# A change to a kernel

A Trainium2 kernel in raw Bass. Each change is traced through the code before it is run; then its result is given, and at the end why.

## The inputs

From the reference program:

~~~python
D_MODEL = 1024
BATCH = 1
SEQ = 512
DEPTH = 2
DEC_BATCH = 1
DEC_SEQ = 512
PAST_LEN = 128
MLA_HEADS = 8
MLA_NOPE = 64
MLA_ROPE = 32
MLA_V = 64
Q_LORA = 256
KV_LORA = 128
ROPE_THETA = 10000.0
Q_BLOCK = 128
GDN_HEADS = 8
GDN_DK = 64
GDN_DV = 64
CONV_WIDTH = 3
CHUNK = 64
D_FF = -(-8 * D_MODEL // (3 * 256)) * 256
NORM_EPS = 1e-6
MIX_WIDTH = MLA_HEADS * MLA_V + GDN_HEADS * GDN_DV
QKV_CH = GDN_HEADS * (2 * GDN_DK + GDN_DV)
IN_SPLITS = (Q_LORA, KV_LORA, MLA_ROPE, QKV_CH, GDN_HEADS * GDN_DV, 2 * GDN_HEADS, 2 * GDN_HEADS)
IN_COLS = sum(IN_SPLITS)
IN_SPLIT_POINTS = tuple(int(v) for v in np.cumsum(IN_SPLITS)[:-1])
kernel_name = "hymba_mla_gdn_bidir_encoder"
_drawn_inputs = setup_inputs
def setup_inputs(seed: int = 0) -> dict:
    key = jax.random.key(seed)
    ks = jax.random.split(key, 20)
    f32 = jnp.float32
    def w(k, shape, fan_in):
        return jax.random.normal(k, shape, f32) * (fan_in ** -0.5)
    def gain(k, shape):
        return 1.0 + 0.02 * jax.random.normal(k, shape, f32)
    dt = jnp.exp(jax.random.uniform(ks[12], (DEPTH, 2, GDN_HEADS), f32, math.log(1e-3), math.log(1e-1)))
    return {
        "x_prompt": jax.random.normal(ks[0], (BATCH, SEQ, D_MODEL), f32),
        "x_sample": jax.random.normal(ks[1], (DEC_BATCH, DEC_SEQ, D_MODEL), f32),
        "norm_attn": gain(ks[2], (DEPTH, D_MODEL)),
        "w_in": w(ks[3], (DEPTH, D_MODEL, IN_COLS), D_MODEL),
        "q_norm": gain(ks[4], (DEPTH, Q_LORA)),
        "w_q_up": w(ks[5], (DEPTH, Q_LORA, MLA_HEADS * (MLA_NOPE + MLA_ROPE)), Q_LORA),
        "kv_norm": gain(ks[6], (DEPTH, KV_LORA)),
        "w_kv_up": w(ks[7], (DEPTH, KV_LORA, MLA_HEADS * (MLA_NOPE + MLA_V)), KV_LORA),
        "conv_w": w(ks[8], (DEPTH, CONV_WIDTH, QKV_CH), CONV_WIDTH),
        "a_log": jnp.log(jax.random.uniform(ks[9], (DEPTH, 2, GDN_HEADS), f32, 1.0, 16.0)),
        "dt_bias": dt + jnp.log(-jnp.expm1(-dt)),
        "gdn_norm": gain(ks[10], (DEPTH, GDN_DV)),
        "w_out": w(ks[11], (DEPTH, MIX_WIDTH, D_MODEL), MIX_WIDTH),
        "norm_ffn": gain(ks[13], (DEPTH, D_MODEL)),
        "w_gate": w(ks[14], (DEPTH, D_MODEL, D_FF), D_MODEL),
        "w_up": w(ks[15], (DEPTH, D_MODEL, D_FF), D_MODEL),
        "w_down": w(ks[16], (DEPTH, D_FF, D_MODEL), D_FF),
        "norm_final": gain(ks[17], (D_MODEL,)),
    }
def setup_inputs(seed=0):
    import zlib
    import numpy as np
    out = dict(_drawn_inputs(seed))
    spreads = {}
    factors = {'q_norm': 8.0, 'kv_norm': 8.0, 'gdn_norm': 3.859, 'norm_ffn': 2.701, 'norm_final': 2.867}
    for name, (base, spread) in spreads.items():
        noise = np.random.default_rng([zlib.crc32(name.encode()), seed]).standard_normal(out[name].shape)
        drawn = base * np.exp(spread * noise) if base else spread * noise
        out[name] = __import__('jax').numpy.asarray(drawn.astype(out[name].dtype))
    for name, factor in factors.items():
        out[name] = (out[name] * factor).astype(out[name].dtype)
    return out
~~~

## The kernel

This version passes the check below. Parts that the changes do not touch are left out, as marked.

~~~python
from contextlib import ExitStack
import numpy as np
import concourse.bass as bass
from concourse import mybir
F32 = mybir.dt.float32
F32R = mybir.dt.float32r
ALU = mybir.AluOpType
ACT = mybir.ActivationFunctionType
AX_X = mybir.AxisListType.X
P = 128
D = 1024
KD = D // P
S = 512
NSEQ = 2
DEPTH = 2
HEADS = 8
NOPE, ROPE, DV = 64, 32, 64
QK = NOPE + ROPE
Q_LORA, KV_LORA = 256, 128
FF = 2816
NF = FF // P
EPS = 1e-6
ATT_SCALE = float(QK) ** -0.5
CH = 64
NCH = S // CH
PAIRS = HEADS // 2
# ... lines 27 to 30 left out
W_IN, W_Q, W_KV, W_OUT, W_GU, W_DOWN = 20, 2, 2, KD, 2 * NF, 3 * KD
B_Q = W_IN
B_KV = B_Q + W_Q
B_OUT = B_KV + W_KV
B_GU = B_OUT + W_OUT
B_DOWN = B_GU + W_GU
BLOCKS = B_DOWN + W_DOWN
BW = KD * P
T_Q = W_IN
T_KN = T_Q + HEADS
T_V = T_KN + HEADS
T_OUT = T_V + S // P
T_GU = T_OUT + KD
T_DOWN = T_GU + 2 * NF
TILES = T_DOWN + KD
# ... lines 46 to 54 stand in the diff
def constants():
    t = np.arange(CH)
    cols, at = [], {}
    def add(name, m):
        full = np.zeros((P, m.shape[1]), np.float32)
# ... lines 60 to 89 left out
    pos = np.arange(S, dtype=np.float32)
# ... lines 91 to 99 left out
def build(nc, xT, w_in, w_q, w_kv, w_out, w_gu, w_down, par, gfin, const, out):
    _, at = constants()
    with ExitStack() as ctx:
        base = 17536
        total = (229344 - base) // 4
        pos = 0
        def take(name, shape, dt=F32):
            nonlocal pos
            n = int(np.prod(shape[1:]))
            assert pos + n <= total, (name, pos + n, total)
            t = nc.alloc_sbuf_tensor_at(name, shape, dt, offset=base + 4 * pos)
            pos += (n + 7) // 8 * 8
            return t
# ... lines 113 to 120 left out
        PAR = take("PAR", [P, NPAR])
        GFIN = take("GFIN", [P, KD])
        NEGA = take("NEGA", [P, 1])
        stat = take("stat", [P, 4, 4])
        sq = take("sq", [P, 2, S])
        rstd = take("rstd", [P, S])
        tmp = take("tmp", [P, 2, S])
        region = pos
        PRJ = take("PRJ", [P, W_IN, S])
        O = PRJ[:, 0:4, :]
# ... lines 131 to 136 stand in the diff
        VS = take("VS", [P, 2, S // P, DV])
        here, pos = pos, h_at + PAIRS * S
        RT = take("RT", [P, 2, S])
        pos = here
        pos = work
        PEXP = take("PEXP", [P, 2, S])
        PT = take("PT", [P, S // P, S])
        pos = work
# ... lines 145 to 150 stand in the diff
            g["r"] = take(f"r{d}", [P, BD])
            g["dtm"], g["db"] = g["r"][:, 0:SW], g["r"][:, SW:]
            g["ssc"] = take(f"ssc{d}", [P, BD])
            g["wk"], g["mt"] = g["ssc"][:, 0:SW], g["ssc"][:, SW:]
            g["rr"] = take(f"rr{d}", [P, 2 * SW])
            g["dte"] = take(f"dte{d}", [P, 2 * SW])
            g["kq"] = take(f"kq{d}", [P, PAIRS, 2, CH])
# ... lines 158 to 161 left out
            here, pos = pos, h_at + (d * KD + PAIRS) * S
            for n in ("kc", "vc", "kbe", "st"):
                g[n] = take(f"{n}{d}", [P, BD])
            pos = here
# ... lines 166 to 168 left out
        pos = region
# ... lines 170 to 172 left out
        def c(name, rows=slice(0, P)):
            a, n = at[name]
            return C[rows, a:a + n]
# ... lines 176 to 189 left out
        bank = [ctx.enter_context(nc.psum_tensor(f"bank{i}", [P, S], F32)) for i in range(8)]
        ss_bank = bank[7]
        def sem(name):
            return ctx.enter_context(nc.semaphore(name))
        const_loaded, x_loaded, par_loaded = sem("const_loaded"), sem("x_loaded"), sem("par_loaded")
        out_written = [sem("out_written0"), sem("out_written1")]
        w_loaded = [sem("w_loaded0"), sem("w_loaded1")]
        w_hi, w_lo, down_part = sem("w_hi_ready"), sem("w_lo_ready"), sem("down_part_used")
        sq_ready, sq_used, ln_ready, rstd_ready = (
            sem("sq_ready"), sem("sq_used"), sem("ln_ready"), sem("rstd_ready"))
        tmp_ready, hi_ready, lo_ready = sem("tmp_ready"), sem("hi_ready"), sem("lo_ready")
        tile_ready = sem("tile_ready")
        tile_free = [sem("tile_free0"), sem("tile_free1")]
        conv_step, silu_ready = sem("conv_step"), sem("silu_ready")
        krope_parts, krope_ready = sem("krope_parts"), sem("krope_ready")
        qrope_parts, qrope_ready = sem("qrope_parts"), sem("qrope_ready")
        head_staged = sem("head_staged")
        sc_ready, max_ready, bias_ready, exp_ready, rsum_ready, prob_ready = (
            sem("scores_ready"), sem("max_ready"), sem("bias_ready"), sem("exp_ready"), sem("rsum_ready"),
            sem("prob_ready"))
        pt_psum, pt_ready, yhi_ready, ylo_ready = (
            sem("pt_psum_ready"), sem("pt_ready"), sem("yhi_ready"),
            sem("ylo_ready"))
# ... lines 213 to 218 stand in the diff
                   "mt_at nat_psum kv masked b1_psum y_psum y_ready z_psum zt_psum t_ready tt_ready ks_psum r_ready vn_psum "
                   "vn_ready su_psum o_psum scaled state_new o_added").split()
        gs = [{n: sem(f"{n}{d}") for n in per_dir} for d in range(2)]
        B = [bank[0:3] + bank[6:7], bank[3:6] + bank[7:8]]
        def wait_x(e, it, half):
            for b in range(2):
                e.wait_ge(tile_free[b], it * (TILES // 2) + (half * (T_GU // 2) + 1))
        def wait_tile_out(e, it, t):
            e.wait_ge(tile_free[t % 2], it * (TILES // 2) + (t // 2 + 2))
        def alone(e):
            e.sem_inc(idle[str(e.engine)], 1)
        block = ctx.enter_context(nc.Block())
        @block.sync
        def _(e):
# ... lines 233 to 239 left out
            with e.Fori(0, DEPTH) as L, e.Fori(0, NSEQ) as s:
                it = L * NSEQ + s
                wait_x(e, it, 0)
                e.dma_start(PAR[:, :], par[bass.ds(L, 1), :, :].rearrange("o p n -> p (o n)")).then_inc(par_loaded, 16)
                def load(b, slot, src, width):
                    e.wait_ge(w_lo, it * BLOCKS + (b + 1))
                    e.dma_start(Wraw[:, slot, 0:width], src).then_inc(w_loaded[slot], 16)
# ... lines 247 to 266 left out
            for s in range(NSEQ):
                for k in range(KD):
                    e.wait_ge(fin_ready, s * KD + k + 1)
                    e.dma_start(out[s, k], tmp[:, k % 2, :]).then_inc(out_written[k % 2], 16)
            for slot in range(2):
                e.wait_ge(out_written[slot], 16 * NSEQ * KD // 2)
        @block.scalar
        def _(e):
            e.wait_ge(const_loaded, 32)
            e.wait_ge(x_loaded, 16 * NSEQ)
            def square(inp, q0, k):
                e.wait_ge(sq_used, q0 + (k + 1 + (k == 0)))
                alone(e)
                e.activation(sq[:, k % 2, :], inp, ACT.Square).then_inc(sq_ready, 1)
            def root(n0, n, q0, k, width):
                e.wait_ge(sq_used, q0 + (k + 2))
                e.activation(rstd[:, :], ss_bank[:, :], ACT.Ln, scale=1.0 / width, bias=c("eps"))\
                    .then_inc(ln_ready, 1)
                e.wait_ge(ln_ready, n0 + (n + 2))
                e.activation(rstd[:, :], rstd[:, :], ACT.Exp, scale=-0.5).then_inc(rstd_ready, 1)
            with e.Fori(0, DEPTH) as L, e.Fori(0, NSEQ) as s:
                it = e.snap(L * NSEQ + s)
                n0, q0, l0, m0 = it * SUMS, it * SQUARES, it * SPLITS, it * TMPS
                b0, t0 = it * BLOCKS, it * TILES
                def split_w(b, slot, width, used):
                    e.wait_ge(w_loaded[slot], b0 * 8 + ((b - slot) * 8 + 16))
                    if used is not None:
                        e.wait_ge(used[0], used[1])
                    e.activation(Whi[:, slot, 0:width], Wraw[:, slot, 0:width], ACT.Copy).then_inc(w_hi, 1)
                def after_tile(t):
                    return tile_ready, t0 + (t + 1)
                def split_tmp(l, dst):
                    e.wait_ge(tmp_ready, m0 + (l + 1))
                    e.activation(dst, tmp[:, l % 2, :], ACT.Copy).then_inc(hi_ready, 1)
                wait_x(e, it, 0)
                for b in range(2):
                    split_w(b, b, BW, None)
                for k in range(KD):
                    square(x_tile(s, k), q0, k)
                root(n0, 0, q0, KD, D)
                for k in range(KD):
                    split_tmp(k, H_hi[:, k, :])
                for t in range(W_IN):
                    b = t + 2
                    split_w(b, b % 2, BW, after_tile(t))
                    if PT_Q <= t < PT_Z:
                        wait_tile_out(e, it, t)
# ... lines 314 to 330 stand in the diff
                split_w(B_KV, 0, S, after_tile(T_Q + 3))
                split_w(B_KV + 1, 1, S, after_tile(T_Q + 7))
                split_w(B_OUT, 0, BW, after_tile(T_KN + 7))
                for t in range(T_V, T_V + S // P):
                    e.wait_ge(tile_ready, t0 + (t + 1))
                    e.activation(V[:, t - T_V, :], bank[t % 2][:, :], ACT.Copy).then_inc(tile_free[t % 2], 1)
                split_w(B_OUT + 1, 1, BW, after_tile(T_V + 3))
                with e.Fori(0, PAIRS) as hp:
                    for odd in range(2):
# ... lines 340 to 345 left out
                        for j in range(4):
# ... lines 347 to 349 left out
                            e.activation(PEXP[:, j % 2, :], bank[2 + j % 2][:, :], ACT.Exp, bias=stat[:, j, 1:2],
                                         scale=ATT_SCALE, accum_out=stat[:, j, 2:3]).then_inc(exp_ready, 1)
# ... lines 352 to 354 left out
                    e.wait_ge(pv_done[1], it * PAIRS + hp + 2)
                    alone(e)
                    e.activation(tile_of(H_hi, hp), bank[6][:, :], ACT.Copy).then_inc(yhi_ready, 1)
                e.wait_ge(par_loaded, it * 16 + 16)
                e.wait_ge(g_zero, it + 1)
                e.activation(G2[0:16, 0, :], PRJ[0:16, PT_MISC, :], ACT.Abs, bias=PAR[0:16, C_DT:C_DT + 1])\
# ... lines 361 to 377 stand in the diff
                e.wait_ge(gt_ready, it + 1)
                e.wait_ge(l2_ready, it * 8 + 8)
                def chunk_of(d, n):
                    return (NCH - 1) - n if d else n
                def stage_cols(d, n):
                    for to, fr in ((4, 8), (12, 0)):
                        e.activation(gdn[d]["col"][:, to:to + 4],
                                     GT[:, bass.ds(chunk_of(d, n), 1), fr + d * 4:fr + d * 4 + 4]
                                     .rearrange("p o g -> p (o g)"), ACT.Copy).then_inc(gs[d]["staged"], 1)
                def stage_kq(d, n):
                    for i, t in enumerate((PT_K, PT_Q)):
                        e.activation(gdn[d]["kq"][:, :, i, :], PRJ[:, t:t + PAIRS, bass.ds(chunk_of(d, n) * CH, CH)],
                                     ACT.Copy)
                def stage_diagonal(d, n, nm, t):
# ... lines 392 to 395 left out
                    cp.then_inc(gs[d]["kv_staged"], 1)
                def decays(st):
                    for d in range(2):
                        g, q = gdn[d], gs[d]
                        e.wait_ge(q["decay_psum"], st + 1)
                        e.activation(g["dte"][:, :], B[d][3][:, :], ACT.Exp).then_inc(q["decay_exp"], 1)
                        e.wait_ge(q["beta_psum"], st + 1)
                        e.activation(g["col"][:, 0:4], B[d][1][:, SW:SW + 4], ACT.Exp)
                        e.activation(g["col"][:, 8:12], B[d][1][:, SW + 4:SW + 8], ACT.Exp).then_inc(q["cols_exp"], 1)
# ... lines 405 to 433 left out
                for d in range(2):
                    g, q = gdn[d], gs[d]
                    e.wait_ge(q["o_added"], it * NCH + 1)
                    e.wait_ge(q["state_new"], it * (NCH + 1) + 1)
                    alone(e)
                    stage_cols(d, 0)
                for d in range(2):
                    stage_kq(d, 0)
                    stage_diagonal(d, 0, "kc", PT_K)
                    stage_diagonal(d, 0, "vc", PT_V)
                decays(it * NCH)
# ... lines 445 to 457 stand in the diff
                    for j in range(2):
                        split_w(i + (B_OUT + 2 + j), j, BW, after_tile(i + (T_OUT + j)))
                wait_x(e, it, 1)
                for k in range(KD):
                    square(x_tile(s, k), q0, Q_FFN + k)
                root(n0, N_FFN, q0, Q_FFN + KD, D)
                for k in range(KD):
                    split_tmp(L_FFN + k, H_hi[:, k, :])
                def gate_up(f, last):
                    for j in range(2):
                        fj = f + j
                        for m in range(2):
# ... lines 470 to 473 left out
                            if m == 0:
                                e.activation(SG[:, j, :], bank[0][:, :], ACT.Silu).then_inc(tile_free[0], 1)
                        e.wait_ge(tile_free[1], it * (TILES // 2) + (fj + (T_GU // 2 + 2)))
                        alone(e)
                        e.activation(tile_of(A_hi, fj) if not last else A_hi[:, fj, :],
                                     tmp[:, (L_A + j) % 2, :], ACT.Copy).then_inc(hi_ready, 1)
# ... lines 480 to 504 left out
            for s in range(NSEQ):
                q0 = DEPTH * NSEQ * SQUARES + s * KD
# ... lines 507 to 512 left out
        def _(e):
            e.wait_ge(const_loaded, 32)
            with e.Fori(0, DEPTH) as L, e.Fori(0, NSEQ) as s:
                it = e.snap(L * NSEQ + s)
                l0, b0, t0 = it * SPLITS, it * BLOCKS, it * TILES
                def low_w(b, slot, width):
                    e.wait_ge(w_hi, b0 + (b + 1))
                    e.tensor_tensor(Wlo[:, slot, 0:width], Wraw[:, slot, 0:width],
                                    Whi[:, slot, 0:width].bitcast(F32), ALU.subtract).then_inc(w_lo, 1)
                def low_tmp(l, parity, dst, hi):
                    e.wait_ge(hi_ready, l0 + (l + 1))
                    e.tensor_tensor(dst, tmp[:, parity, :], hi.bitcast(F32), ALU.subtract).then_inc(lo_ready, 1)
                for b in range(2):
# ... lines 526 to 537 stand in the diff
                    low_w(B_OUT + b, b, BW)
                wait_tile_out(e, it, T_V + 2)
                wait_tile_out(e, it, T_V + 3)
                e.wait_ge(qrope_ready, it * HEADS + HEADS)
                alone(e)
                with e.Fori(0, PAIRS) as hp:
                    for odd in range(2):
                        e.wait_ge(pv_done[odd], it * PAIRS + hp + 1)
                        alone(e)
                        e.tensor_copy(RT[0:QK, odd, :], tile_of(QH, hp * 2 + odd, slice(0, QK))).then_inc(head_staged, 1)
                        e.tensor_copy(VS[:, odd, :, :], V[:, :, bass.ds((hp * 2 + odd) * DV, DV)])\
                            .then_inc(head_staged, 1)
                e.wait_ge(ylo_ready, it * PAIRS + PAIRS + 1)
                alone(e)
                e.memset(G[0:48, :], 0.0).then_inc(g_zero, 1)
                e.wait_ge(gate_step, it * 5 + 5)
                e.wait_ge(decay_step, it * 3 + 3)
                alone(e)
                e.memset(O, 0.0).then_inc(o_zero, 1)
                for d in range(2):
                    for n in ("kc", "vc", "st"):
                        ms = e.memset(gdn[d][n][:, :], 0.0)
                    ms.then_inc(gs[d]["state_new"], 1)
                def decay_rhs(st):
                    for d in range(2):
                        g, q = gdn[d], gs[d]
                        e.wait_ge(q["staged"], st * 2 + 2)
                        e.tensor_tensor(pairs(g["rr"][:, 0:SW]), spread(g["col"][:, 12:16], PAIRS),
                                        each(c(f"upto{d}")), ALU.mult).then_inc(q["decay_rhs"], 1)
                        e.tensor_tensor(pairs(g["rr"][:, SW:]), spread(g["col"][:, 4:8], PAIRS),
                                        each(c("eye_pair")), ALU.mult).then_inc(q["decay_rhs"], 1)
                def step(n, last):
                    st = e.snap(it * NCH + n)
                    for l in range(LEVELS):
                        for d in range(2):
# ... lines 573 to 580 left out
                            e.tensor_tensor(halves(g["ml"][:, l % 2, :]), twice(g["mt"]),
                                            join.to_broadcast([P, PAIRS, 2, CH]), ALU.mult).then_inc(q["masked"], 1)
                    for d in range(2):
# ... lines 584 to 588 left out
                        e.tensor_tensor(pairs(g["ssc"][:, :]), pairs(g["st"][:, :]),
                                        spread(g["col"][:, 8:12], PAIRS, P), ALU.mult).then_inc(q["scaled"], 1)
# ... lines 591 to 620 left out
                with e.Fori(1, KD // 2) as half:
                    j = half * 2
                    for jj in range(2):
                        for r in range(3):
                            low_w(j * 3 + (B_DOWN + 3 * jj + r), (3 * jj + r) % 2, DOWN_K[r] * P)
        @block.vector
        def _(e):
            e.wait_ge(const_loaded, 32)
            e.wait_ge(x_loaded, 16 * NSEQ)
            with e.Fori(0, DEPTH) as L, e.Fori(0, NSEQ) as s:
                it = e.snap(L * NSEQ + s)
# ... lines 632 to 641 stand in the diff
                for k in range(KD):
                    normalise(x_tile(s, k), PAR[:, C_NA + k:C_NA + k + 1], 0, k)
                for t in range(PT_Z):
                    e.wait_ge(tile_ready, t0 + (t + 1))
                    pb, free = bank[t % 2], tile_free[t % 2]
                    if t < PT_Q:
                        e.tensor_copy(PRJ[:, t, :], pb[:, :]).then_inc(free, 1)
                        continue
                    w = [PAR[:, C_CONV + 3 * (t - PT_Q) + i:C_CONV + 3 * (t - PT_Q) + i + 1] for i in range(3)]
                    y = PRJ[:, t, :]
                    e.tensor_scalar(y, pb[:, :], w[1], None, ALU.mult).then_inc(conv_step, 1)
                    e.wait_ge(conv_step, it * 24 + (2 * (t - PT_Q) + 1))
                    e.scalar_tensor_tensor(y[:, 1:S], pb[:, 0:S - 1], w[0], y[:, 1:S], ALU.mult, ALU.add)\
                        .then_inc(conv_step, 1)
# ... lines 656 to 664 stand in the diff
                    .then_inc(krope_parts, 1)
                e.wait_ge(krope_parts, it * 3 + 2)
                e.tensor_tensor(r0, r0, r1, ALU.add).then_inc(krope_parts, 1)
                e.wait_ge(krope_ready, it + 1)
                for h in range(HEADS):
                    t = T_Q + h
                    pb = bank[t % 2]
                    e.wait_ge(tile_ready, t0 + (t + 1))
                    if h:
                        e.wait_ge(qrope_ready, it * HEADS + h)
                    e.tensor_tensor(r0, pb[64:96, :], c("rope", slice(64, 96)), ALU.mult).then_inc(qrope_parts, 1)
                    e.tensor_tensor(r1, pb[96:128, :], c("rope", slice(96, 128)), ALU.mult).then_inc(qrope_parts, 1)
                    e.tensor_copy(QH[0:64, h, :], pb[0:64, :]).then_inc(tile_free[t % 2], 1)
                    e.wait_ge(qrope_parts, it * 16 + (2 * h + 2))
                    e.tensor_tensor(QH[64:96, h, :], r0, r1, ALU.add).then_inc(qrope_ready, 1)
                for h in range(HEADS):
                    t = T_KN + h
                    e.wait_ge(tile_ready, t0 + (t + 1))
                    e.tensor_copy(KH[0:64, h, :], bank[t % 2][0:64, :]).then_inc(tile_free[t % 2], 1)
                with e.Fori(0, PAIRS) as hp:
                    for odd in range(2):
                        h4 = (it * HEADS + hp * 2 + odd) * 4
                        def maximum(j):
# ... lines 688 to 691 left out
                            e.tensor_scalar(stat[:, j, 1:2], stat[:, j, 0:1], -ATT_SCALE, None, ALU.mult)\
                                .then_inc(bias_ready, 1)
                        maximum(0)
                        for j in range(4):
                            if j < 3:
                                maximum(j + 1)
                            e.wait_ge(exp_ready, h4 + (j + 1))
                            e.reciprocal(stat[:, j, 3:4], stat[:, j, 2:3]).then_inc(rsum_ready, 1)
                            e.wait_ge(rsum_ready, h4 + (j + 1))
                            e.tensor_scalar(PEXP[:, j % 2, :], PEXP[:, j % 2, :], stat[:, j, 3:4], None, ALU.mult)\
                                .then_inc(prob_ready, 1)
# ... lines 703 to 712 stand in the diff
                e.tensor_scalar(G[0:16, :], G2[0:16, 1, :], NEGA[0:16, 0:1], -1.0, ALU.mult, ALU.mult)\
# ... lines 714 to 721 stand in the diff
                        g, q = gdn[d], gs[d]
                        e.wait_ge(q["decay_exp"], st + 1)
                        e.tensor_tensor(pairs(g["dtm"]), pairs(g["dte"][:, 0:SW]), each(c(f"upto{d}")), ALU.mult)\
                            .then_inc(q["dtm"], 1)
                    for d in range(2):
                        g, q = gdn[d], gs[d]
                        e.wait_ge(q["cols_exp"], st + 1)
                        e.wait_ge(q["dtm"], st + 1)
                        e.tensor_tensor(g["db"], g["dtm"], B[d][1][:, 0:SW], ALU.mult).then_inc(q["db"], 1)
                def step(n, last):
                    st = e.snap(it * NCH + n)
                    chunk = [n, (NCH - 1) - n]
                    for d in range(2):
                        g, q = gdn[d], gs[d]
                        e.wait_ge(q["state_new"], st + it + 1)
                        e.tensor_tensor(g["wk"], g["dte"][:, SW:], B[d][1][:, 0:SW], ALU.mult).then_inc(q["db"], 1)
# ... lines 738 to 788 left out
                    for d in range(2):
# ... lines 790 to 794 left out
                        e.wait_ge(gs[1 - d]["o_added"], st + (1 + d))
                        alone(e)
                        oc = O[:, :, bass.ds(chunk[d] * CH, CH)]
                        e.tensor_tensor(oc, oc, pairs(B[d][0][:, 0:SW]), ALU.add).then_inc(q["o_added"], 1)
                decays(it * NCH)
                e.wait_ge(o_zero, it + 1)
                alone(e)
# ... lines 802 to 810 stand in the diff
                    if t == 0:
                        wait_tile_out(e, it, W_IN - 2)
                        wait_tile_out(e, it, W_IN - 1)
                    e.tensor_tensor(tmp[:, (L_Y + t) % 2, :], O[:, t, :], PRJ[:, PT_Z + t, :], ALU.mult)\
                        .then_inc(tmp_ready, 1)
                def residual(t, b, k):
                    e.wait_ge(tile_ready, t0 + t + 1)
                    xt = X[:, bass.ds(s, 1), bass.ds(k, 1), :].rearrange("p o k t -> p (o k t)")
                    e.tensor_tensor(xt, xt, bank[b][:, :], ALU.add).then_inc(tile_free[b], 1)
                with e.Fori(0, KD // 2) as half:
# ... lines 821 to 826 left out
                with e.Fori(0, NF // 2) as half:
                    f = half * 2
                    for j in range(2):
                        e.wait_ge(tile_ready, t0 + ((f + j) * 2 + (T_GU + 2)))
                        e.wait_ge(tile_free[0], it * (TILES // 2) + (f + j + (T_GU // 2 + 2)))
                        tmp_free(f + (L_A + j))
                        e.tensor_tensor(tmp[:, (L_A + j) % 2, :], SG[:, j, :], bank[1][:, :], ALU.mult)\
                            .then_inc(tile_free[1], 1)
# ... lines 835 to 839 left out
            for s in range(NSEQ):
                for k in range(KD):
                    n = s * KD + k
                    e.wait_ge(rstd_ready, DEPTH * NSEQ * SUMS + s + 1)
                    if n == 0:
                        e.wait_ge(lo_ready, DEPTH * NSEQ * SPLITS + 2)
                    if n >= 2:
                        e.wait_ge(out_written[k % 2], 16 * (n // 2))
                    e.scalar_tensor_tensor(tmp[:, k % 2, :], X[:, s, k, :], GFIN[:, k:k + 1], rstd[:, :],
                                           ALU.mult, ALU.mult).then_inc(fin_ready, 1)
        @block.tensor
        def _(e):
            e.wait_ge(const_loaded, 32)
            def sum_squares(ones, n_idx, q_idx, k, slot, first, last):
                e.wait_ge(sq_ready, q_idx + (k + 1))
                if first:
                    e.wait_ge(ln_ready, n_idx + 1)
                e.matmul(ss_bank[:, :], ones, sq[:, slot, :], start=first, stop=last).then_inc(sq_used, 1)
            with e.Fori(0, DEPTH) as L, e.Fori(0, NSEQ) as s:
                it = e.snap(L * NSEQ + s)
                n0, q0, l0 = it * SUMS, it * SQUARES, it * SPLITS
                b0, t0 = it * BLOCKS, it * TILES
                def bank_free(t, b):
                    e.wait_ge(tile_free[b], it * (TILES // 2) + ((t - b) // 2 + 1))
                def weights(b):
                    e.wait_ge(w_lo, b0 + (b + 3))
                def three(out_, w, a, first, last):
                    e.matmul(out_, w[0], a[0], start=first, stop=False)
                    e.matmul(out_, w[0], a[1], start=False, stop=False)
# ... lines 869 to 891 stand in the diff
                    if h % PAIRS == 0:
                        weights(B_Q + slot)
                    bank_free(t, t % 2)
                    for k in range(2):
                        mm = three(bank[t % 2][:, :], w_part(slot, k * S + (h % PAIRS) * P, P),
                                   (QN_hi[:, k, :], QN_lo[:, k, :]), k == 0, k == 1)
                    mm.then_inc(tile_ready, 1)
                weights(B_KV)
                for h in range(HEADS):
                    t = T_KN + h
                    bank_free(t, t % 2)
                    three(bank[t % 2][0:64, :], w_part(0, h * NOPE, NOPE), (QN_hi[:, 2, :], QN_lo[:, 2, :]),
                          True, True).then_inc(tile_ready, 1)
                weights(B_KV + 1)
                for k in range(S // P):
# ... lines 907 to 910 left out
                    three(bank[t % 2][:, :], lat, wv, True, True).then_inc(tile_ready, 1)
# ... lines 912 to 915 left out
                with e.Fori(0, PAIRS) as hp:
                    for odd in range(2):
# ... lines 918 to 926 left out
                        def turn(j):
# ... lines 928 to 930 left out
                            for k in range(4):
                                mm = e.transpose(bank[4 + j % 2][:, k * P:(k + 1) * P],
                                                 PEXP[:, j % 2, k * P:(k + 1) * P], c("eye"))
                            mm.then_inc(pt_psum, 1)
# ... lines 935 to 940 left out
                        e.wait_ge(pt_ready, h4 + 4)
                        if not odd:
                            e.wait_ge(ylo_ready, it * PAIRS + hp + 1)
                        for k in range(4):
# ... lines 945 to 950 stand in the diff
                for n in range(NCH):
                    for p in range(2):
# ... lines 953 to 960 stand in the diff
                        rr = rhs[:, p * w:(p + 1) * w] if rhs.shape[1] > w else rhs
                        mm = e.matmul(dst[:, p * w:(p + 1) * w], lhs[:, p * P:(p + 1) * P], rr,
                                      start=start, stop=stop)
                    return mm
                def decays(st):
                    for d in range(2):
                        g, q = gdn[d], gs[d]
                        e.wait_ge(q["decay_rhs"], st * 2 + 2)
                        alone(e)
# ... lines 970 to 978 left out
                def step(n, last):
# ... lines 980 to 987 left out
                    for d in range(2):
                        g, q = gdn[d], gs[d]
                        e.wait_ge(q["o_added"], st + 1)
# ... lines 991 to 1030 left out
                    if not last:
                        for d in range(2):
                            e.wait_ge(gs[d]["mt_at"], st * 2 + 2)
                        decays(st + 1)
                    for d in range(2):
# ... lines 1036 to 1041 left out
                        for p in range(PAIRS):
                            w = slice(p * P, (p + 1) * P)
                            t = slice(p * CH, (p + 1) * CH)
                            e.matmul(B[d][0][:, t], g["st"][:, w], g["qg"][:, t], start=True, stop=False)
                            mm = e.matmul(B[d][0][:, t], g["vn"][:, w], g["at"][:, t], start=False, stop=True)
                        mm.then_inc(q["o_psum"], 1)
                decays(it * NCH)
                for d in range(2):
                    betas(d)
# ... lines 1051 to 1075 stand in the diff
                    for j in range(2):
                        e.wait_ge(tile_free[j], it * (TILES // 2) + (i + (T_DOWN // 2 + 1)))
                        k0 = 0
                        for r, nk in enumerate(DOWN_K):
                            weights(i * 6 + (B_DOWN + 3 * j + r))
                            for k in range(nk):
                                mm = three(bank[j][:, :], w_part((3 * j + r) % 2, k * P, P),
                                           (A_hi[:, k0 + k, :], A_lo[:, k0 + k, :]), k0 + k == 0, k0 + k == NF - 1)
                            mm.then_inc(tile_ready if r == 2 else down_part, 1)
                            k0 += nk
            for s in range(NSEQ):
                n0, q0 = DEPTH * NSEQ * SUMS + s, DEPTH * NSEQ * SQUARES + s * KD
# ... lines 1088 to 1134 left out
~~~

## The check

Each version is built for the chip and then run in the instruction-level simulator with its race detector on. The run must end, and the outputs must be finite and agree with the reference within bounds. A version can fail by a data race, a semaphore race, a deadlock, NaN or inf, wrong values, a read of memory that it has not written, or a refusal by the build. The simulator fills memory that was never written with NaN and refuses most reads of bytes that still belong to an earlier tile.

## Change 1, to the kernel above

~~~diff
--- before.py
+++ after.py
@@ -46,9 +46,10 @@
 L_LAT, L_Y, L_FFN, L_A = KD, KD + 3, KD + 7, 2 * KD + 7
 SPLITS = L_A + NF
 TMPS = L_A
-N_LAT, N_L2, N_Y, N_FFN, SUMS = 1, 3, 11, 15, 16
-Q_LAT, Q_L2, Q_Y, Q_FFN, SQUARES = KD, KD + 3, KD + 11, KD + 15, 2 * KD + 15
+N_FFN, SUMS = 1, 2
+Q_FFN, SQUARES = KD, 2 * KD
 PT_QLAT, PT_KVLAT, PT_MISC, PT_Q, PT_K, PT_V, PT_Z = 0, 2, 3, 4, 8, 12, 16
+LAT_SQ_AT, LAT_SUM_AT = 6, 10
 ROW_B = 32
 C_NA, C_NF, C_QN, C_KVN, C_CONV, C_DT, C_ALOG, C_GN = 0, 8, 16, 18, 19, 55, 56, 57
 NPAR = 58
@@ -131,6 +132,9 @@
         work = pos
         QN_hi = take("QN_hi", [P, 3, S], F32R)
         QN_lo = take("QN_lo", [P, 3, S], F32R)
+        here = pos
+        LAT = take("LAT", [P, 5, S])
+        pos = here
         KH = take("KH", [QK, HEADS, S])
         QH = take("QH", [QK, HEADS, S])
         V = take("V", [P, S // P, HEADS * DV])
@@ -145,6 +149,10 @@
         GT = take("GT", [P, NCH, 16])
         G = take("G", [P, S])
         G2 = take("G2", [P, 2, S])
+        here = pos
+        SQ8 = take("SQ8", [P, 8, S])
+        RS8 = take("RS8", [P, 8, S])
+        pos = here
         gdn = []
         for d in range(2):
             g = {n: take(f"{n}{d}", [P, SW]) for n in "qg at".split()}
@@ -213,6 +221,9 @@
         pv_done = [sem("pv_done_even"), sem("pv_done_odd")]
         g_zero, gate_step, decay_step = sem("g_zero"), sem("gate_step"), sem("decay_step")
         gt_psum, gt_ready, l2_ready, o_zero = sem("gt_psum_ready"), sem("gt_ready"), sem("l2_ready"), sem("o_zero")
+        lat_sq, lat_sum, lat_ln, lat_rstd = sem("lat_sq_ready"), sem("lat_sum_ready"), sem("lat_ln"), sem("lat_rstd_ready")
+        head_sq, head_sum, head_ln, head_rstd = (
+            sem("head_sq_ready"), sem("head_sum_ready"), sem("head_ln"), sem("head_rstd_ready"))
         gated_step, fin_ready = sem("gated_step"), sem("fin_ready")
         idle = {str(x.engine): sem(f"idle_{i}") for i, x in enumerate((nc.tensor, nc.vector, nc.scalar, nc.gpsimd))}
         per_dir = ("staged kv_staged decay_rhs decay_psum beta_psum decay_exp cols_exp dtm db kbe_qg kk_psum "
@@ -314,17 +325,23 @@
                         e.activation(PRJ[:, t, :], PRJ[:, t, :], ACT.Silu).then_inc(silu_ready, 1)
                     elif t >= PT_Z:
                         e.activation(PRJ[:, t, :], bank[t % 2][:, :], ACT.Silu).then_inc(tile_free[t % 2], 1)
-                for t in range(PT_Q):
-                    wait_tile_out(e, it, t)
-                for k in range(2):
-                    square(PRJ[:, PT_QLAT + k, :], q0, Q_LAT + k)
-                e.wait_ge(tmp_ready, m0 + KD)
-                root(n0, N_LAT, q0, Q_LAT + 2, Q_LORA)
-                for k in range(2):
-                    split_tmp(L_LAT + k, QN_hi[:, k, :])
-                square(PRJ[:, PT_KVLAT, :], q0, Q_LAT + 2)
-                root(n0, N_LAT + 1, q0, Q_LAT + 3, KV_LORA)
-                split_tmp(L_LAT + 2, QN_hi[:, 2, :])
+                    if t == LAT_SQ_AT:
+                        for k in range(3):
+                            wait_tile_out(e, it, PT_QLAT + k)
+                        for k in range(3):
+                            e.activation(LAT[:, k, :], PRJ[:, PT_QLAT + k, :], ACT.Square).then_inc(lat_sq, 1)
+                    elif t == LAT_SUM_AT + 1:
+                        for i, width in enumerate((Q_LORA, KV_LORA)):
+                            e.wait_ge(lat_sum, it * 2 + (i + 1))
+                            e.activation(LAT[:, 3 + i, :], bank[6 + i][:, :], ACT.Ln, scale=1.0 / width, bias=c("eps"))\
+                                .then_inc(lat_ln, 1)
+                        e.wait_ge(lat_ln, it * 2 + 2)
+                        e.activation(LAT[:, 3:5, :], LAT[:, 3:5, :], ACT.Exp, scale=-0.5).then_inc(lat_rstd, 1)
+                    elif t == W_IN - 3:
+                        for k in range(2):
+                            split_tmp(L_LAT + k, QN_hi[:, k, :])
+                    elif t == W_IN - 2:
+                        split_tmp(L_LAT + 2, QN_hi[:, 2, :])
                 e.wait_ge(krope_parts, it * 3 + 3)
                 e.activation(KH[64:96, :, :], RT[64:96, 0:1, :].to_broadcast([ROPE, HEADS, S]), ACT.Copy)\
                     .then_inc(krope_ready, 1)
@@ -361,17 +378,21 @@
                     .then_inc(gate_step, 1)
                 e.wait_ge(gate_step, it * 5 + 1)
                 e.activation(G2[0:16, 0, :], G2[0:16, 0, :], ACT.Exp, scale=-1.0).then_inc(gate_step, 1)
-                e.wait_ge(gate_step, it * 5 + 2)
+                e.activation(NEGA[0:16, :], PAR[0:16, C_ALOG:C_ALOG + 1], ACT.Exp).then_inc(gate_step, 1)
+                e.activation(G[32:48, :], PRJ[32:48, PT_MISC, :], ACT.Sigmoid).then_inc(gate_step, 1)
+                e.wait_ge(gate_step, it * 5 + 4)
                 e.activation(G2[0:16, 0, :], G2[0:16, 0, :], ACT.Ln, bias=c("ones")[0:16, 0:1])\
                     .then_inc(gate_step, 1)
-                e.activation(NEGA[0:16, :], PAR[0:16, C_ALOG:C_ALOG + 1], ACT.Exp).then_inc(gate_step, 1)
-                e.activation(G[32:48, :], PRJ[32:48, PT_MISC, :], ACT.Sigmoid).then_inc(gate_step, 1)
-                e.wait_ge(silu_ready, it * 12 + 12)
-                for t in range(8):
-                    square(PRJ[:, PT_Q + t, :], q0, Q_L2 + t)
-                    if t:
-                        e.wait_ge(l2_ready, it * 8 + t)
-                    root(n0, N_L2 + t, q0, Q_L2 + t + 1, 1)
+                def head_norms(done, n, b0, width):
+                    for t in range(n):
+                        e.wait_ge(head_sum, it * 12 + (done + t + 1))
+                        e.activation(RS8[:, t, :], bank[b0 + t][:, :], ACT.Ln, scale=1.0 / width, bias=c("eps"))\
+                            .then_inc(head_ln, 1)
+                    for t in range(0, n, 2):
+                        e.wait_ge(head_ln, it * 12 + (done + t + 2))
+                        e.activation(RS8[:, t:t + 2, :], RS8[:, t:t + 2, :], ACT.Exp, scale=-0.5)\
+                            .then_inc(head_rstd, 1)
+                head_norms(0, 8, 0, 1)
                 e.wait_ge(gt_psum, it + 1)
                 e.activation(GT[:, :, :].rearrange("p n g -> p (n g)"), bank[2][:, 0:NCH * 16], ACT.Copy)\
                     .then_inc(gt_ready, 1)
@@ -445,13 +466,8 @@
                 with e.Fori(0, NCH - 1) as n:
                     step(n, False)
                 step(NCH - 1, True)
-                for d in range(2):
-                    e.wait_ge(gs[d]["o_added"], it * NCH + NCH + 1)
+                head_norms(8, 4, 2, DV)
                 for t in range(4):
-                    square(O[:, t, :], q0, Q_Y + t)
-                    if t:
-                        e.wait_ge(gated_step, it * 4 + t)
-                    root(n0, N_Y + t, q0, Q_Y + t + 1, DV)
                     split_tmp(L_Y + t, H_hi[:, 4 + t, :])
                 with e.Fori(0, W_OUT // 2) as half:
                     i = half * 2
@@ -526,12 +542,14 @@
                     low_w(b, b, BW)
                 for k in range(KD):
                     low_tmp(k, k % 2, H_lo[:, k, :], H_hi[:, k, :])
-                with e.Fori(0, W_IN // 2) as half:
+                with e.Fori(0, W_IN // 2 - 1) as half:
                     i = half * 2
                     for j in range(2):
                         low_w(i + (2 + j), j, BW)
                 for k in range(3):
                     low_tmp(L_LAT + k, (L_LAT + k) % 2, QN_lo[:, k, :], QN_hi[:, k, :])
+                for j in range(2):
+                    low_w(W_IN + j, j, BW)
                 for b in range(2):
                     low_w(B_KV + b, b, S)
                 for b in range(2):
@@ -632,10 +650,12 @@
                 n0, l0, t0 = it * SUMS, it * SPLITS, it * TILES
                 def tmp_free(l):
                     e.wait_ge(lo_ready, l0 + (l + 1 + (isinstance(l, int) and l == 0)))
-                def normalise(inp, gain, n, l):
-                    e.wait_ge(rstd_ready, n0 + (n + 1))
+                def normalise(inp, gain, n, l, scale=None):
+                    if scale is None:
+                        scale = rstd[:, :]
+                        e.wait_ge(rstd_ready, n0 + (n + 1))
                     tmp_free(l)
-                    e.scalar_tensor_tensor(tmp[:, l % 2, :], inp, gain, rstd[:, :], ALU.mult, ALU.mult)\
+                    e.scalar_tensor_tensor(tmp[:, l % 2, :], inp, gain, scale, ALU.mult, ALU.mult)\
                         .then_inc(tmp_ready, 1)
                 wait_x(e, it, 0)
                 e.wait_ge(par_loaded, it * 16 + 16)
@@ -656,9 +676,10 @@
                     e.wait_ge(conv_step, it * 24 + (2 * (t - PT_Q) + 2))
                     e.scalar_tensor_tensor(y[:, 0:S - 1], pb[:, 1:S], w[2], y[:, 0:S - 1], ALU.mult, ALU.add)\
                         .then_inc(free, 1)
+                e.wait_ge(lat_rstd, it + 1)
                 for k in range(2):
-                    normalise(PRJ[:, PT_QLAT + k, :], PAR[:, C_QN + k:C_QN + k + 1], N_LAT, L_LAT + k)
-                normalise(PRJ[:, PT_KVLAT, :], PAR[:, C_KVN:C_KVN + 1], N_LAT + 1, L_LAT + 2)
+                    normalise(PRJ[:, PT_QLAT + k, :], PAR[:, C_QN + k:C_QN + k + 1], None, L_LAT + k, LAT[:, 3, :])
+                normalise(PRJ[:, PT_KVLAT, :], PAR[:, C_KVN:C_KVN + 1], None, L_LAT + 2, LAT[:, 4, :])
                 r0, r1 = RT[64:96, 0, :], RT[64:96, 1, :]
                 e.tensor_tensor(r0, PRJ[64:96, PT_MISC, :], c("rope", slice(64, 96)), ALU.mult).then_inc(krope_parts, 1)
                 e.tensor_tensor(r1, PRJ[96:128, PT_MISC, :], c("rope", slice(96, 128)), ALU.mult)\
@@ -703,10 +724,16 @@
                     e.wait_ge(yhi_ready, it * PAIRS + hp + 1)
                     e.tensor_tensor(tile_of(H_lo, hp), bank[6][:, :], tile_of(H_hi, hp).bitcast(F32), ALU.subtract)\
                         .then_inc(ylo_ready, 1)
+                e.wait_ge(silu_ready, it * 12 + 12)
+                e.wait_ge(ylo_ready, it * PAIRS + PAIRS + 1)
+                alone(e)
+                for t in range(8):
+                    y = PRJ[:, PT_Q + t, :]
+                    e.tensor_tensor(SQ8[:, t, :], y, y, ALU.mult).then_inc(head_sq, 1)
                 e.wait_ge(g_zero, it + 1)
                 e.tensor_scalar(G2[0:16, 1, :], PRJ[0:16, PT_MISC, :], PAR[0:16, C_DT:C_DT + 1], 0.0, ALU.add, ALU.max)\
                     .then_inc(decay_step, 1)
-                e.wait_ge(gate_step, it * 5 + 4)
+                e.wait_ge(gate_step, it * 5 + 5)
                 e.wait_ge(decay_step, it * 3 + 1)
                 e.tensor_tensor(G2[0:16, 1, :], G2[0:16, 1, :], G2[0:16, 0, :], ALU.add).then_inc(decay_step, 1)
                 e.wait_ge(decay_step, it * 3 + 2)
@@ -714,8 +741,8 @@
                     .then_inc(decay_step, 1)
                 for t in range(8):
                     y = PRJ[:, PT_Q + t, :]
-                    e.wait_ge(rstd_ready, n0 + (N_L2 + t + 1))
-                    e.scalar_tensor_tensor(y, y, CH ** -0.5 if t < PAIRS else 1.0, rstd[:, :], ALU.mult, ALU.mult)\
+                    e.wait_ge(head_rstd, it * 6 + (t // 2 + 1))
+                    e.scalar_tensor_tensor(y, y, CH ** -0.5 if t < PAIRS else 1.0, RS8[:, t, :], ALU.mult, ALU.mult)\
                         .then_inc(l2_ready, 1)
                 def decays(st):
                     for d in range(2):
@@ -802,9 +829,14 @@
                 with e.Fori(0, NCH - 1) as n:
                     step(n, False)
                 step(NCH - 1, True)
+                for d in range(2):
+                    e.wait_ge(gs[d]["o_added"], it * NCH + NCH + 1)
+                alone(e)
                 for t in range(4):
-                    e.wait_ge(rstd_ready, n0 + (N_Y + t + 1))
-                    e.scalar_tensor_tensor(O[:, t, :], O[:, t, :], PAR[:, C_GN:C_GN + 1], rstd[:, :],
+                    e.tensor_tensor(SQ8[:, t, :], O[:, t, :], O[:, t, :], ALU.mult).then_inc(head_sq, 1)
+                for t in range(4):
+                    e.wait_ge(head_rstd, it * 6 + (4 + t // 2 + 1))
+                    e.scalar_tensor_tensor(O[:, t, :], O[:, t, :], PAR[:, C_GN:C_GN + 1], RS8[:, t, :],
                                            ALU.mult, ALU.mult).then_inc(gated_step, 1)
                     e.wait_ge(gated_step, it * 4 + (t + 1))
                     tmp_free(L_Y + t)
@@ -869,23 +901,32 @@
                     return e.matmul(out_, w[1], a[0], start=False, stop=last)
                 def w_part(slot, a, n):
                     return Whi[:, slot, a:a + n], Wlo[:, slot, a:a + n]
-                def dense(slot, b):
+                def dense(slot, b, k0=KD, split=None):
                     for k in range(KD):
+                        if k >= k0:
+                            e.wait_ge(lo_ready, l0 + (split + k + 3))
                         mm = three(bank[b][:, :], w_part(slot, k * P, P), (H_hi[:, k, :], H_lo[:, k, :]),
                                    k == 0, k == KD - 1)
                     return mm
                 for k in range(KD):
                     sum_squares(c("ones"), n0, q0, k, k % 2, k == 0, k == KD - 1)
-                e.wait_ge(lo_ready, l0 + (KD + 2))
+                def dense_pair(i, b, t, k0=KD, split=None):
+                    for j in range(2):
+                        weights(i * 2 + (b + j))
+                        e.wait_ge(tile_free[j], it * (TILES // 2) + (i + (t // 2 + 1)))
+                        alone(e)
+                        dense(j, j, KD if j else k0, split).then_inc(tile_ready, 1)
+                dense_pair(0, 0, 0, 0, 0)
+                with e.Fori(1, LAT_SUM_AT // 2) as i:
+                    dense_pair(i, 0, 0)
+                e.wait_ge(lat_sq, it * 3 + 3)
                 alone(e)
-                with e.Fori(0, W_IN // 2) as i:
-                    for j in range(2):
-                        weights(i * 2 + j)
-                        e.wait_ge(tile_free[j], it * (TILES // 2) + (i + 1))
-                        dense(j, j).then_inc(tile_ready, 1)
-                for k in range(2):
-                    sum_squares(c("ones"), n0 + N_LAT, q0, Q_LAT + k, (Q_LAT + k) % 2, k == 0, k == 1)
-                sum_squares(c("ones"), n0 + N_LAT + 1, q0, Q_LAT + 2, (Q_LAT + 2) % 2, True, True)
+                for k in range(3):
+                    mm = e.matmul(bank[6 + k // 2][:, :], c("ones"), LAT[:, k, :], start=k != 1, stop=k != 0)
+                    if k:
+                        mm.then_inc(lat_sum, 1)
+                with e.Fori(LAT_SUM_AT // 2, W_IN // 2) as i:
+                    dense_pair(i, 0, 0)
                 e.wait_ge(lo_ready, l0 + (L_LAT + 3 + 2))
                 for h in range(HEADS):
                     t, slot = T_Q + h, h // PAIRS
@@ -945,6 +986,16 @@
                             mm = e.matmul(bank[6][64 * odd:64 * odd + 64, :], VS[:, odd, k, :], PT[:, k, :],
                                           start=(k == 0), stop=(k == 3))
                         mm.then_inc(pv_done[odd], 1)
+                def head_sums(done, n, b0):
+                    for t in range(n):
+                        e.wait_ge(head_sq, it * 12 + (done + t + 1))
+                        alone(e)
+                        e.matmul(bank[b0 + t][:, :], c("ones_pair"), SQ8[:, t, :], start=True, stop=True)\
+                            .then_inc(head_sum, 1)
+                wait_tile_out(e, it, T_V + 2)
+                wait_tile_out(e, it, T_V + 3)
+                head_sums(0, 8, 0)
+                e.wait_ge(head_ln, it * 12 + 8)
                 e.wait_ge(decay_step, it * 3 + 3)
                 e.wait_ge(gate_step, it * 5 + 5)
                 alone(e)
@@ -953,8 +1004,6 @@
                         mm = e.matmul(bank[2][64 * p:64 * p + 64, n * 16:n * 16 + 16],
                                       G[0:48, n * CH:(n + 1) * CH], c(f"pick{p}", slice(0, 48)), start=True, stop=True)
                 mm.then_inc(gt_psum, 1)
-                for t in range(8):
-                    sum_squares(c("ones_pair"), n0 + N_L2 + t, q0, Q_L2 + t, (Q_L2 + t) % 2, True, True)
                 def heads(dst, lhs, rhs, start=True, stop=True):
                     w = dst.shape[1] // PAIRS
                     for p in range(PAIRS):
@@ -1051,25 +1100,16 @@
                 with e.Fori(0, NCH - 1) as n:
                     step(n, False)
                 step(NCH - 1, True)
-                for t in range(4):
-                    sum_squares(c("ones_pair"), n0 + N_Y + t, q0, Q_Y + t, (Q_Y + t) % 2, True, True)
-                e.wait_ge(lo_ready, l0 + (L_Y + 4 + 2))
+                head_sums(8, 4, 2)
                 e.wait_ge(ylo_ready, it * PAIRS + PAIRS + 1)
-                alone(e)
-                with e.Fori(0, W_OUT // 2) as i:
-                    for j in range(2):
-                        weights(i * 2 + (B_OUT + j))
-                        e.wait_ge(tile_free[j], it * (TILES // 2) + (i + (T_OUT // 2 + 1)))
-                        dense(j, j).then_inc(tile_ready, 1)
+                dense_pair(0, B_OUT, T_OUT, 4, L_Y - 4)
+                with e.Fori(1, W_OUT // 2) as i:
+                    dense_pair(i, B_OUT, T_OUT)
                 for k in range(KD):
                     sum_squares(c("ones"), n0 + N_FFN, q0, Q_FFN + k, (Q_FFN + k) % 2, k == 0, k == KD - 1)
-                e.wait_ge(lo_ready, l0 + (L_FFN + KD + 2))
-                alone(e)
-                with e.Fori(0, NF) as f:
-                    for j in range(2):
-                        weights(f * 2 + (B_GU + j))
-                        e.wait_ge(tile_free[j], it * (TILES // 2) + (f + (T_GU // 2 + 1)))
-                        dense(j, j).then_inc(tile_ready, 1)
+                dense_pair(0, B_GU, T_GU, 0, L_FFN)
+                with e.Fori(1, NF) as f:
+                    dense_pair(f, B_GU, T_GU)
                 e.wait_ge(lo_ready, l0 + (SPLITS + 2))
                 alone(e)
                 with e.Fori(0, KD // 2) as i:
~~~

### Trace

1. Hunks in order.
   - Constants: `SUMS` becomes 2, `SQUARES` 16; `LAT_SQ_AT, LAT_SUM_AT = 6, 10`.
   - `LAT` [P,5,S] shares bytes with `KH`. `SQ8` and `RS8` share bytes with the gdn tiles.
   - Eight new semaphores for the latent and head norms.
   - Scalar: latent squares at t=6, roots at t=11, splits at t=17 and 18; gates reordered; `head_norms` added.
   - Pool: the `low_w` loop is one trip shorter; blocks 20 and 21 come after the latent `low_tmp`.
   - Vector: `normalise` takes a scale; latent norms wait on `lat_rstd`; `SQ8` squares on Vector; l2 and gated norms use `RS8`.
   - Tensor: `dense_pair`; latent sums into banks 6 and 7 between tiles 9 and 10; `head_sums` into banks 0-7, later 2-5.

2. Counts. `SUMS=2` covers roots 0 and `N_FFN`=1; `SQUARES=16` covers 8+8 squares with `Q_FFN`=8. Per iteration `lat_sq` gets 3, `lat_sum` 2 (k=1 and k=2), `lat_ln` 2, `lat_rstd` 1. `head_sq`, `head_sum` and `head_ln` get 8+4=12, `head_rstd` 4+2=6. The waits use 3, 2, 2, 1, 12, 12, 12 and 6. They agree.

3. Latent matmuls: `start=k != 1, stop=k != 0` gives k=0 start in bank 6, k=1 stop in bank 6, k=2 both in bank 7. Is bank 7 still being read? The Ln of `root(n0, 0, ...)` precedes the t=6 squares on Scalar, and its Exp waited `ln_ready`; Tensor waits `lat_sq`. Closed.

4. Can the interleaving deadlock? Tile 9 needs `weights(9)`, split at t=7 after tile 7, while the squares' own waits at t=6 ask for tiles 0-2 evacuated. At t=11 `split_w(13)` needs tile 11, which Tensor issues after the sums. At t=17 `split_tmp(8)` needs Vector past tile 15 and `tmp_free(8)`, which is lo count 9, already met after the first eight `low_tmp`. `normalise` of l=10 needs count 11, that is 9 `low_tmp` done above the offset of 2, so Pool must finish l=8; Pool's trips 0..8 end with blocks 18 and 19, split at t=16 and 17. At t=18 `split_w(20)` needs block 20 loaded, which needs w_lo 21, given by block 18. Pool then does l=8,9,10 and blocks 20,21. No cycle.

5. `LAT` against `KH`. The bytes are written by Scalar at t=6 and t=11 before Vector reads them behind `lat_rstd`. `KH[64:96]` is written after `krope_parts` 3, and Scalar has by then waited `tmp_ready` for l=10, so the `LAT` reads are done. Closed.

6. The krope lines after the latent norms deserve a trace, because the wait ahead of them changed. The write is `e.tensor_tensor(r0, PRJ[64:96, PT_MISC, :], ...)` with `r0, r1 = RT[64:96, 0, :], RT[64:96, 1, :]`. `RT` is placed by `here, pos = pos, h_at + PAIRS * S`, so it lies at tiles 4 and 5 of whatever starts at `h_at`. The definition of `h_at` is in left-out lines. The gdn tiles at `h_at + (d * KD + PAIRS) * S` take 4 tiles for each d at a stride of KD tiles, beside `tile_of(H_hi, hp)` which fills tiles 0..3. That matches two adjacent KD-tile arrays, `H_hi` and `H_lo`; `RT` then aliases tiles 4 and 5 of the first.

7. Who reads those tiles? `dense` reads `(H_hi[:, k, :], H_lo[:, k, :])` for k=0..7 in every input tile 0..19, so partitions 64:96 of k=4 and k=5 are read as late as tile 19.

8. What ordered `RT` behind tile 19 before? `normalise(..., N_LAT, ...)` waited `rstd_ready`; that root needed the latent `sum_squares`, issued on Tensor after the whole `W_IN // 2` loop. All 20 tiles had run. The change moves the sums ahead of tile 10 and replaces the wait by `e.wait_ge(lat_rstd, it + 1)`, reached at t=11.

9. Does another wait still order it? Vector's own loop is `for t in range(PT_Z)`, so it has seen tile 15 at most. `normalise` with l=10 waits lo count 11, which is Pool's l=8. Pool ran block 19's `low_w` before that, and block 19's split waited `after_tile(17)`; `split_tmp(8)` also follows the t=17 split on Scalar. So krope's first write comes after tile 17. Tiles 18 and 19 are not implied by anything: the split of block 20, which waits tile 18, stands on Scalar after the l=8 and l=9 splits, and Pool's `low_w(20)` comes after l=10. The diff prints the lines from `lat_rstd` through r0 and r1 without a gap, and they hold no other wait.

10. Is it ordered the other way, with tile 19 before `RT`? Tensor needs `weights(19)`, count 22, which is Pool's `low_w(19)`, and `tile_free[1]` from tile 17's evacuation. After `low_w(19)` Pool goes straight to l=8, which releases Vector's third norm and then krope. Tile 19 has 24 matmuls of 512 columns and sits behind tile 18's 24. The Trainium skill's architecture page says the engines run in parallel and meet only through semaphores. The write of `RT[64:96]` and Tensor's reads of `H_hi[:, 4:6, :]` are therefore unordered. Were timing to let krope win, columns 18 and 19 of the projection would also take rope data as input.

11. Remaining places. Gates: the Ln waits count 4, which includes the abs and its Exp; Vector waits 5. Closed. `SQ8` first writes follow `ylo_ready` PAIRS+1, after the last `pv_done`, so PT and `KH` are finished. Gdn staging waits `l2_ready` 8, after all `RS8` reads, and those follow all `SQ8` matmuls. Closed.

12. Head banks: 0 and 1 wait V's evacuation; bank 6 was read before `ylo_ready`; `gt` into bank 2 waits `head_ln` 8. The output pair's k=4 waits L_Y+3, the first gated split. The FFN pair waits `L_FFN + k + 3`. These close.

13. Weighing: one fault, on every iteration. Vector's krope writes land on H tiles that Tensor's input tiles 18 and 19 may still read, with no wait between. The left-out `h_at` is the only reservation, and its other uses point to H. No cycle of waits was found ahead of it, so the forecast is a data race reported at the `RT` write.

Verdict before the run: it fails with a data race (chance of passing: 8 in 100).

### Result

The version failed with a data race.

~~~text
RaceCondition: Single-core race (core 0)
WRITE(RT_71) without proper synchronization with prior op READ(H_hi_50) which is PE instruction #480, but this WRITE is only synchronized with PE instructions through #443.
Prior Instruction I-3807 :  PE Matmult out=[dt.float32@bank1_set:[[512, 128], [1, 512]]] in=[dt.float32r@H_hi_50_set+2048:[[4096, 128], [1, 512]], dt.float32r@Whi_53_set+1536:[[2048, 128], [1, 128]]] start_tensor_calc=False stop_tensor_calc=False tile_size=(128, 128) tile_position=(0, 0) 
Current Instruction I-2577 : DVE TensorTensor out=[dt.float32@RT_71_set+65536:[[1024, 32], [1, 512]]] in=[dt.float32@PRJ_63_set+656896:[[10240, 32], [1, 512]], dt.float32@C_55_set+188832:[[2913, 32], [1, 512]]] op=AluOpType.mult  update:S[krope_parts]++1
~~~

## Trying a fix

Step 10 names it. Through #443, 8 + 18 * 24 + 3 matmuls, Vector is ordered up to tile 17; READ #480 is tile 19's thirteenth matmul, `H_hi` k=4 into bank1. The WRITE is r0, `RT_71` at partition 64. Vector needs tile 19's `tile_ready` before `krope_parts` work.

~~~diff
--- before.py
+++ after.py
@@ -682,4 +682,5 @@
                 normalise(PRJ[:, PT_KVLAT, :], PAR[:, C_KVN:C_KVN + 1], None, L_LAT + 2, LAT[:, 4, :])
                 r0, r1 = RT[64:96, 0, :], RT[64:96, 1, :]
+                e.wait_ge(tile_ready, t0 + W_IN)
                 e.tensor_tensor(r0, PRJ[64:96, PT_MISC, :], c("rope", slice(64, 96)), ALU.mult).then_inc(krope_parts, 1)
                 e.tensor_tensor(r1, PRJ[96:128, PT_MISC, :], c("rope", slice(96, 128)), ALU.mult)\
~~~

Count `t0 + W_IN` is reached by tile 19's last matmul, so both r0 and r1 follow every input read of H. The wait stands after all three latent norms, so Scalar's and Pool's splits still proceed, and tile 19 needs only block 19 and tile 17's evacuation: no cycle. Later `tile_ready` increments follow the counted ones on Tensor. The risk is a second fault in the new SQ8, RS8 or bank sharing, which left-out lines could hide. Chance of passing: 82 in 100.

The patched version passed the check.

The pass confirms that `e.wait_ge(tile_ready, t0 + W_IN)` cures the race and closes no cycle of waits; the patched version was not run on a chip. It gives up the overlap of krope with tiles 18 and 19 and keeps the early latent sums. The forecast's "tile 19 needs only block 19 and tile 17's evacuation" is too narrow: Tensor issues in order, so tile 18, block 18 and tile 16's evacuation are needed too.

## Why change 1 failed

A write needs order behind each earlier read of the bytes it shares; the message reports a write that lacks it. In the first kernel `rstd_ready` for `N_LAT` gave it, since the latent sums followed all `W_IN` tiles on Tensor. A chip is exposed too: the bytes are shared, and the Trainium skill's architecture page says engines meet only through semaphores. Whether columns come out wrong would depend on timing (not run).

The trace in hindsight. The forecast of a data race at the `RT` write was right. Steps 7 to 10 decided it, and they hold. Step 6 rested on the left-out `h_at` and inferred the overlap; the message's pair of `RT` and `H_hi` bears it out for `RT` slot 0. The trace named no second fault, and the patched version, which adds one wait and leaves the reordered gates and the head norms unedited, passed.

To carry over. When sums are moved ahead of the end of a matmul loop, the wait on their result no longer covers the loop's later reads; check each write behind that wait for buffers aliased onto the operands, and recount which tile the remaining waits reach.
